# A change to a kernel

A Trainium2 kernel in raw Bass. Each change is traced through the code before it is run; then its result is given, and at the end why.

## The inputs

From the reference program:

~~~python
D_MODEL = 1024
BATCH = 1
SEQ = 256
DEPTH = 2
CHUNK = 64
Q_BLOCK = 128
EPS = 1e-6
MASK_VALUE = -1e30
TINY = 1e-30
H_A = 4
DK_A = D_MODEL // 16
DV_A = 2 * DK_A
ROT_DIM = DK_A // 4
ROPE_THETA = 500000.0
H_B = 4
DK_B = D_MODEL // 16
DV_B = D_MODEL // 16
C_WIDTH = D_MODEL // 4
CONV_WIDTH = 3
D_MIX = H_A * DV_A + H_B * DV_B + C_WIDTH
SPLIT_SIZES = (H_A * 2 * DK_A, H_A * 2 * DK_A, H_A * DV_A,
               H_B * DK_B, H_B * DK_B, H_B * DV_B, H_B * DV_B,
               C_WIDTH, C_WIDTH, C_WIDTH)
D_IN = H_A * (4 * DK_A + DV_A) + H_B * (2 * DK_B + 2 * DV_B) + 3 * C_WIDTH
N_GROUPS = 4
EXPERTS_PER_GROUP = 8
N_EXPERTS = N_GROUPS * EXPERTS_PER_GROUP
TOP_K_INNER = 2
D_EXPERT = D_MODEL // 2
MOE_BLOCK = 256
kernel_name = "hymba_style_hybrid_diffattn_hgrn2_shortconv_hmoe"
_drawn_inputs = setup_inputs
def setup_inputs(seed: int = 0) -> dict:
    key = jax.random.key(seed)
    ks = jax.random.split(key, 24)
    f32 = jnp.float32
    def nrm(k, shape, scale):
        return jax.random.normal(k, shape, f32) * scale
    def gain(k, shape):
        return 1.0 + 0.02 * jax.random.normal(k, shape, f32)
    x = jax.random.normal(ks[0], (BATCH, SEQ, D_MODEL), f32)
    offsets = jax.random.randint(ks[1], (BATCH, 1), 0, 64, dtype=jnp.int32) * CHUNK
    positions = (offsets + jnp.arange(SEQ, dtype=jnp.int32)[None, :]).astype(jnp.int32)
    return {
        "x": x,
        "positions": positions,
        "norm_mix_g": gain(ks[2], (DEPTH, D_MODEL)),
        "w_in": nrm(ks[3], (DEPTH, D_MODEL, D_IN), D_MODEL ** -0.5),
        "attn_q_norm_g": gain(ks[4], (DEPTH, DK_A)),
        "attn_k_norm_g": gain(ks[5], (DEPTH, DK_A)),
        "lambda_q1": nrm(ks[6], (DEPTH, DK_A), 0.1),
        "lambda_k1": nrm(ks[7], (DEPTH, DK_A), 0.1),
        "lambda_q2": nrm(ks[8], (DEPTH, DK_A), 0.1),
        "lambda_k2": nrm(ks[9], (DEPTH, DK_A), 0.1),
        "attn_subln_g": gain(ks[10], (DEPTH, DV_A)),
        "hgrn_lower_bounds": nrm(ks[11], (DEPTH, H_B * DK_B), 0.5),
        "hgrn_norm_g": gain(ks[12], (DEPTH, DV_B)),
        "conv_w": nrm(ks[13], (DEPTH, CONV_WIDTH, C_WIDTH), CONV_WIDTH ** -0.5),
        "w_out": nrm(ks[14], (DEPTH, D_MIX, D_MODEL), D_MIX ** -0.5),
        "norm_ffn_g": gain(ks[15], (DEPTH, D_MODEL)),
        "router_group_w": nrm(ks[16], (DEPTH, D_MODEL, N_GROUPS), D_MODEL ** -0.5),
        "router_group_b": nrm(ks[17], (DEPTH, N_GROUPS), 0.01),
        "router_expert_w": nrm(ks[18], (DEPTH, D_MODEL, N_EXPERTS), D_MODEL ** -0.5),
        "router_expert_b": nrm(ks[19], (DEPTH, N_EXPERTS), 0.01),
        "expert_w_gate": nrm(ks[20], (DEPTH, N_EXPERTS, D_MODEL, D_EXPERT), D_MODEL ** -0.5),
        "expert_w_up": nrm(ks[21], (DEPTH, N_EXPERTS, D_MODEL, D_EXPERT), D_MODEL ** -0.5),
        "expert_w_down": nrm(ks[22], (DEPTH, N_EXPERTS, D_EXPERT, D_MODEL), D_EXPERT ** -0.5),
    }
def setup_inputs(seed=0):
    import zlib
    import numpy as np
    out = dict(_drawn_inputs(seed))
    spreads = {}
    factors = {'attn_k_norm_g': 2.931,
     'hgrn_lower_bounds': 2.819,
     'hgrn_norm_g': 4.457,
     'router_group_b': 14.993,
     'router_expert_b': 10.726,
     'lambda_q2': 3.245,
     'attn_subln_g': 3.07,
     'norm_ffn_g': 3.719}
    for name, (base, spread) in spreads.items():
        noise = np.random.default_rng([zlib.crc32(name.encode()), seed]).standard_normal(out[name].shape)
        drawn = base * np.exp(spread * noise) if base else spread * noise
        out[name] = __import__('jax').numpy.asarray(drawn.astype(out[name].dtype))
    for name, factor in factors.items():
        out[name] = (out[name] * factor).astype(out[name].dtype)
    return out
~~~

## The kernel

This version passes the check below. Parts that the changes do not touch are left out, as marked.

~~~python
import math
from contextlib import ExitStack
import numpy as np
import concourse.bass as bass
from concourse import mybir
F32 = mybir.dt.float32
I32 = mybir.dt.int32
U32 = mybir.dt.uint32
ALU = mybir.AluOpType
ACT = mybir.ActivationFunctionType
AX = mybir.AxisListType.X
ds = bass.ds
P = 128
CONSTS = 45
IDENT_MADE = 13
# ... lines 16 to 24 stand in the diff
        self.sem, self.per, self.credit = sem, per, credit
    def after(self, turn, n):
        return turn * self.per + (n + self.credit)
class Chain:
    def __init__(self, signal, turn):
        self.own, self.turn, self.sem, self.n = signal, turn, signal.sem, 0
    def step(self):
        self.n += 1
        return self.sem
    def last(self):
        return self.own.after(self.turn, self.n)
    def end(self):
        assert self.n == self.own.per, (self.sem, self.n, self.own.per)
def hybrid_trunk(nc, a, out):
    DEPTH, D = a["norm_mix_g"].shape
    SEQ = a["x"].shape[1]
    D_IN = a["w_in"].shape[2]
    TI = SEQ // P
    KT = D // P
    DK = a["attn_q_norm_g"].shape[1]
    DV = a["attn_subln_g"].shape[1]
    HA = 4
    HC = 2 * HA
# ... lines 48 to 53 left out
    NE = a["router_expert_w"].shape[2]
# ... lines 55 to 60 left out
    UG = 4
    GROUPS = NE // UG
# ... lines 63 to 71 left out
    with ctx:
        def sb(name, shape, dt=F32):
            return ctx.enter_context(nc.sbuf_tensor(name, shape, dt))
        def sig(name, per, credit=0):
            return Signal(ctx.enter_context(nc.semaphore(name)), per, credit)
# ... lines 77 to 82 left out
        before = sb("before", [P, P])
        ones = sb("ones", [P, P])
        iota = sb("iota", [P, P])
# ... lines 86 to 96 left out
        gffn = sb("gffn", [P, DEPTH, KT])
# ... lines 98 to 117 left out
        bq, bf, aq, cbT, ccT, cxT = u[:, 0, :], u[:, 1, :], u[:, 2:6, :], u[:, 10, :], u[:, 11, :], u[:, 12, :]
# ... lines 119 to 130 left out
        sel = u[:, 6, 0:TI * P].rearrange("p (i c) -> p i c", i=TI)
# ... lines 132 to 161 left out
        ssq, rstd = col(0, 2), col(4, 2)
# ... lines 163 to 168 left out
        codes, gates = col(128, 4), col(132, 4)
# ... lines 170 to 191 left out
        bank = [psum[:, i, :] for i in range(8)]
        c_aq, c_ak, c_av, c_bq, c_bi, c_cb, c_cx = 0, 512, 1024, 1536, 2048, 2560, 3072
        assert c_cx + CW == D_IN
        SECTIONS = [(c_aq, 512, 3), (c_bq, 512, 4), (c_ak, 512, 5), (c_bi, 512, 0), (c_cb, 512, 1), (c_av, 512, 2),
                    (c_cx, 256, AHEAD)]
        AQ, B, AK, BI, C, AV, CX = range(7)
# ... lines 198 to 204 stand in the diff
        QKT_BANKS = ((7, 5), (7, 6))
        SCORE_BANKS = ((5, 3), (3, 5, 6, 7))
        WT_BANK, PV_BANK, OB_BANK = (1, 3, 0), (4, 5), 7
# ... lines 208 to 214 left out
        PLACES = FIRST + SECOND + LATER * (GROUPS - 3) + LAST[0:UG - 1] + [LAST[UG - 1][0:1]]
# ... lines 216 to 232 left out
        def loads(s, i):
            if s in (IN_HT, IN_ROWS, ASIDE):
                return ROW_LOADS if s == IN_ROWS else 1
            before = sum(s == at for _, _, at in SECTIONS) + sum(s == at for at in WOUT)
# ... lines 237 to 252 left out
        seed_ps = sig("seed_ps", 4)
        gate_ps, tail_half, tail_ps = sig("gate_ps", 1), sig("tail_half", 4), sig("tail_ps", TI)
# ... lines 255 to 261 stand in the diff
        z_diff, z_exp, z_ok = sig("z_diff", 8), sig("z_exp", 8), sig("z_ok", 8)
        lev_ps, lev_sb = sig("lev_ps", 9), sig("lev_sb", 9)
        qk_sq, qk_ok = sig("qk_sq", 2), sig("qk_ok", 2)
# ... lines 265 to 273 left out
        conv_ok, lam_sum, lam_exp = sig("conv_ok", 1), sig("lam_sum", 0), sig("lam_exp", 0)
        restart_ok, cleared, rows_read = sig("restart_ok", 2), sig("cleared", 2), sig("rows_read", 1)
        op_ps, x_mixed = sig("op_ps", 4), sig("x_mixed", 4)
# ... lines 277 to 282 stand in the diff
                self.gat_ok = sig(t + "gat_ok", 1)
                self.sel_ok, self.gath_ps, self.xg_ok = sig(t + "sel_ok", 1), sig(t + "gath_ps", 2), sig(t + "xg_ok", 2)
                self.gat_ps, self.gat_sb = sig(t + "gat_ps", 1), sig(t + "gat_sb", 1)
# ... lines 286 to 289 left out
        main = Experts("m_", ring_full)
        last_dve = sig("last_dve", DVE_LAST)
# ... lines 292 to 296 left out
        GU_BANK = (4, 6)
        SUM_BANK = (0, 1, 2, 3)
        LAST_GU = (6, 7)
        def settle(e):
            e.sem_inc(settled.sem, 1)
# ... lines 302 to 323 left out
        def _(e):
# ... lines 325 to 356 left out
            e.dma_start(gffn[:, :, :], by_feature("norm_ffn_g")).then_inc(router_in.sem, 16)
# ... lines 358 to 363 left out
            for l in range(DEPTH):
# ... lines 365 to 372 left out
                def half_down(dst, s, ex, half):
                    src = a["expert_w_down"][l:l + 1, ds(ex, 1)].rearrange("l e (p j) n -> p (l e j) n", p=P)
                    e.dma_start(dst, src[:, 2 * half:2 * half + 2, :]).then_inc(ring_full[s].sem, 16)
# ... lines 376 to 383 left out
                if l:
                    e.wait_ge(main.gu_ps.sem, main.gu_ps.after(first, -2))
                    first_section(l)
                    mixer_section(l, 1)
                    e.wait_ge(main.ye_ps.sem, main.ye_ps.after(first, -2))
                    mixer_section(l, 2)
                    e.wait_ge(main.gu_ps.sem, main.gu_ps.after(first, -1))
# ... lines 391 to 399 left out
                e.wait_ge(proj_ps.sem, proj_ps.after(l, projected("aq1")))
                part(ring_full, place(l, FIRST[0][0]), 0, 0)
                e.wait_ge(proj_ps.sem, proj_ps.after(l, projected("bf")))
                part(ring_full, place(l, FIRST[3][0]), 3, 0)
                e.wait_ge(proj_ps.sem, proj_ps.after(l, projected("ak1")))
# ... lines 405 to 410 left out
                e.wait_ge(proj_ps.sem, proj_ps.after(l, projected("cx")))
                part(ring_full, place(l, FIRST[1][1]), 1, 1)
                e.wait_ge(proj_ps.sem, proj_ps.after(l, projected("av1")))
# ... lines 414 to 490 left out
        def _(e):
# ... lines 492 to 500 left out
            def gates_and_convolution(e, l):
# ... lines 502 to 504 left out
                cb, cc, cx = (t.rearrange("p (c t) -> p c t", c=2) for t in (cbT, ccT, cxT))
                e.wait_ge(row_sb.sem, row_sb.after(l, 1))
                e.wait_ge(proj_sb.sem, proj_sb.after(l, evicted("cc")))
# ... lines 508 to 510 left out
                e.wait_ge(proj_sb.sem, proj_sb.after(l, evicted("cb")))
                G.tensor_tensor(cb, cb, by_token, ALU.mult).then_inc(conv_scaled.sem, 1)
                e.wait_ge(proj_sb.sem, proj_sb.after(l, evicted("cx")))
# ... lines 514 to 566 left out
            nc.gpsimd.iota(thr_grp, [[UG, MAXX // UG]], base=0, channel_multiplier=0, allow_small_or_imprecise_dtypes=True).then_inc(made.step(), 1)
# ... lines 568 to 576 left out
            for l in range(DEPTH):
                cleared_buffers(e, l)
                gates_and_convolution(e, l)
                if l < DEPTH - 1:
                    again = Chain(masks_again, l)
                    e.wait_ge(main.gu_ps.sem, main.gu_ps.after(l * GROUPS, 1))
# ... lines 583 to 585 left out
        def _(e):
            T = nc.tensor
            for S in (main, extra):
                e.sem_inc(S.gu_ps.sem, 2)
                e.sem_inc(S.ye_ps.sem, 2)
# ... lines 591 to 594 left out
            def keep_warm(turns, b):
                for n in range(turns):
                    T.matmul(bank[b][:, :], ident[:, :], h[:, 0, 0:4, :], start=True, stop=True)
            def transposed_rows(i, rows):
                for half in range(2):
                    for k in range(4):
                        last = T.transpose(bank[2 * i + half][:, k * P:k * P + P], rows[:, 4 * half + k, :], ident[:, :])
                    last.then_inc(ht_ps.sem, 1)
# ... lines 603 to 610 left out
            def gathered(S, turn):
                e.wait_ge(S.sel_ok.sem, S.sel_ok.after(turn, 1))
                for half in range(2):
                    for k in range(4):
                        for i in range(TI):
                            last = T.matmul(bank[GU_BANK[half]][:, k * P:k * P + P], h[:, i, 4 * half + k, :], sel[:, i, :],
                                            start=(i == 0), stop=(i == TI - 1))
                    last.then_inc(S.gath_ps.sem, 1)
            def last_experts(l, turn, slots, loaded):
# ... lines 620 to 668 left out
                def last_scatter(t, q, final):
                    rows = slice(CAP * q, CAP * q + CAP)
                    return T.matmul(bank[SUM_BANK[2 * t + q // 2]][:, q % 2 * 2 * P:q % 2 * 2 * P + 2 * P], spreadT[rows, t * P:t * P + P],
# ... lines 672 to 674 left out
                for n, (t, q) in enumerate(((0, 1), (0, 3), (1, 0), (1, 2))):
                    e.wait_ge(tail_half.sem, tail_half.after(l, n + 1))
                    last = last_scatter(t, q, True)
# ... lines 678 to 689 stand in the diff
                e.wait_ge(S.ye_act.sem, S.ye_act.after(turn, 4))
                e.wait_ge(S.ye_dve.sem, S.ye_dve.after(turn, 4))
                for n in range(4):
                    i, half = n // 2, n % 2
                    T.matmul(bank[SUM_BANK[n]][:, :], gatT[:, i * P:i * P + P], ye[:, half * 512:half * 512 + 512],
                             start=False, stop=False).then_inc(S.scat_ps.sem, 1)
            def expert_units(S, turn, order, slots, loaded, first_group=False):
                for part, i in order:
                    sg, su, sd = slots[i]
                    if part == "up":
                        e.wait_ge(S.full[sg].sem, loaded(sg, i))
                        e.wait_ge(S.full[su].sem, loaded(su, i))
                        if first_group and i < 2:
                            halves = [[slot(s)[:, k * 512:k * 512 + 512] for k in range(KT)] if s != IN_ROWS else up_rows for s in (sg, su)]
                            for part in range(2):
                                for k in range(KT):
                                    if i == 0 and part == 0 and k % 4 == 0:
                                        e.wait_ge(S.xg_ok.sem, S.xg_ok.after(turn, 1 + k // 4))
                                    for j in range(4):
                                        last = T.matmul(bank[GU_BANK[i]][CAP * j:CAP * j + CAP, P * part:P * part + P],
# ... lines 710 to 735 left out
            for l in range(DEPTH):
# ... lines 737 to 756 left out
                def rows_out(name):
                    e.wait_ge(proj_sb.sem, proj_sb.after(l, evicted(name)))
# ... lines 759 to 819 left out
                e.wait_ge(ht_sb.sem, ht_sb.after(l, 1))
                c0, width, s = SECTIONS[AQ]
                Waq = ring[:, place(l, s), 0:KT * width].rearrange("p (k n) -> p k n", k=KT)
                for k in range(KT):
                    if k == KT // 2:
                        e.wait_ge(ht_sb.sem, ht_sb.after(l, 2))
# ... lines 826 to 831 left out
                    last = T.matmul(bank[PROJ_BANK["aq0"]][:, :], hT[:, k, 0:P], Waq[:, k, :], start=(k == 0), stop=(k == KT - 1))
                last.then_inc(proj_ps.sem, 1)
                e.wait_ge(rstd_ok.sem, rstd_ok.after(l, 1))
                for i in range(TI):
                    last = T.matmul(bank[6][:, i * P:i * P + P], ones[:, :], diag[:, i, :], start=True, stop=True)
                last.then_inc(row_ps.sem, 1)
                e.wait_ge(ht_sb.sem, ht_sb.after(l, 4))
                project_rows(Waq, "aq1")
                W = section(B)
                project_columns(W, "bq", 0)
                if l == 0:
                    e.wait_ge(rows_in.sem, 32)
                    T.transpose(bank[0][:, 0:DEPTH * 8], prow, ident[0:DEPTH * 8, 0:DEPTH * 8]).then_inc(pro_pe.sem, 1)
                e.wait_ge(row_sb.sem, row_sb.after(l, 1))
                project_columns(W, "bf", 1)
                W = section(AK)
                rows_out("aq0")
                project_rows(W, "ak0")
# ... lines 850 to 856 stand in the diff
                project_columns(Wc, "cc", 1)
                rows_out("bi0")
                e.wait_ge(qkt_sb.sem, qkt_sb.after(l, 2))
# ... lines 860 to 862 left out
                project_rows(Wav, "av0")
                level_out(0)
                qk_transposes(1)
                rows_out("cc")
# ... lines 867 to 870 left out
                project_columns(Wc, "cb", 0)
# ... lines 872 to 931 left out
                def router_logits(i):
                    if i == 0:
                        e.wait_ge(router_in.sem, 16 * (1 + 4 * DEPTH))
                    for k in range(KT):
                        if k % 4 == 0:
                            e.wait_ge(ht_sb.sem, ht_sb.after(l, 5 + 2 * i + k // 4))
                        last = T.matmul(bank[4][:, i * 64:i * 64 + NE + NG], hT[:, k, i * P:i * P + P], wr[:, l, k, :],
# ... lines 939 to 950 left out
                for n in range(4):
                    T.matmul(bank[SUM_BANK[n]][:, :], ident[:, :], x[:, n // 2, n % 2 * 512:n % 2 * 512 + 512],
                             start=True, stop=False).then_inc(seed_ps.sem, 1)
                e.wait_ge(picks_ok.sem, picks_ok.after(l, 1))
                T.matmul(bank[5][:, 0:TI * NE], before[:, :], picks[:, :, :], start=True, stop=False)
                T.matmul(bank[5][:, NE:2 * NE], ones[:, :], picks[:, 0, :], start=False, stop=True).then_inc(rank_ps.sem, 1)
# ... lines 957 to 969 stand in the diff
                    experts(main, l * GROUPS + g, IN_TURN, later, turn_loaded(g))
                count, prior = extra_groups(e, l)
                with e.If(count > 0):
                    with e.Fori(0, count) as t:
                        e.wait_ge(main.scat_ps.sem, main.scat_ps.after(l * GROUPS + GROUPS - 1, 0))
                        experts(extra, prior + t, IN_TURN, later, lambda s, i: xring_full[s].after(prior + t, 16 * (i // 2 + 1)))
                last_experts(l, l * GROUPS + GROUPS - 1, final, unit_loaded(GROUPS - 1))
        @block.scalar
        def _(e):
            A = nc.scalar.activation
            def experts(S, turn, order):
# ... lines 981 to 983 left out
                A(gatT, bank[7][:, TI * P:2 * TI * P], ACT.Copy).then_inc(S.gat_sb.sem, 1)
                expert_units(S, turn, order[ahead:])
            def last_experts(l, turn):
                S, i = main, UG - 1
                e.wait_ge(S.gat_ps.sem, S.gat_ps.after(turn, 1))
                A(gat_both, bank[7][:, :], ACT.Copy).then_inc(S.gat_sb.sem, 1)
                expert_units(S, turn, LAST_TURN)
                e.wait_ge(gate_ps.sem, gate_ps.after(l, 1))
                A(sil[i % 2], bank[LAST_GU[0]][:, 0:P], ACT.Exp, scale=-1.0).then_inc(S.gu_exp.sem, 1)
                e.wait_ge(S.ye_ps.sem, S.ye_ps.after(turn, UG))
                A(ye_last[0:P // 2, :], bank[5][0:P // 2, 0:2 * P], ACT.Copy).then_inc(S.ye_act.sem, 1)
                for t in range(TI):
                    e.wait_ge(tail_ps.sem, tail_ps.after(l, t + 1))
                    A(x[:, t, 512:1024], bank[SUM_BANK[2 * t + 1]][:, :], ACT.Copy).then_inc(taken_act.sem, 1)
            def expert_units(S, turn, order):
                for part, i in order:
                    if part == "up":
                        e.wait_ge(S.gu_ps.sem, S.gu_ps.after(turn, i + 1))
                        A(sil[i % 2], bank[GU_BANK[i % 2]][:, 0:P], ACT.Exp, scale=-1.0).then_inc(S.gu_exp.sem, 1)
# ... lines 1003 to 1007 left out
            for l in range(DEPTH):
                def row_squares(n, i):
                    if n:
                        e.wait_ge(sums_ok.sem, sums_ok.after(l, n))
                    A(x_junk, x[:, i, :], ACT.Square, accum_out=ssq[:, i:i + 1]).then_inc(sums_ok.sem, 1)
                def copy_out(name):
                    e.wait_ge(proj_ps.sem, proj_ps.after(l, projected(name)))
                    dst, src = u[:, ROW_OF[name], :], bank[PROJ_BANK[name]][:, :]
                    if name in ("cb", "cc", "cx"):
                        A(dst, src, ACT.Copy).then_inc(proj_sb.sem, 1)
                    else:
                        i = int(name[2])
                        A(dst, src, ACT.Copy, scale=rstd[:, i:i + 1]).then_inc(proj_sb.sem, 1)
                def decays(n):
# ... lines 1022 to 1025 left out
                    if n == 8:
# ... lines 1027 to 1029 left out
                        A(zv[:, :, 3, :], dv[:, :, 3, :], ACT.Exp).then_inc(z_exp.sem, 1)
# ... lines 1031 to 1033 left out
                    A(zv[:, :, 1, :], (gv if LEVELS[n] == CHUNK else dv)[:, :, 1, :], ACT.Exp).then_inc(z_exp.sem, 1)
                def qk_squares(i):
                    e.wait_ge(proj_sb.sem, proj_sb.after(l, evicted(("ak0", "ak1")[i])))
                    if i:
                        e.wait_ge(qk_ok.sem, qk_ok.after(l, 1))
                    A(smf[:, 0:2 * 512].rearrange("p (j n) -> p j n", j=2), qk[:, :, i, :], ACT.Square).then_inc(qk_sq.sem, 1)
                def qkt_out(i):
                    for j in range(2):
                        e.wait_ge(qkt_ps.sem, qkt_ps.after(l, 2 * i + j + 1))
                        A(qkT[:, HA * j:HA * j + HA, i * P:i * P + P], bank[QKT_BANKS[i][j]][:, :].rearrange("p (h c) -> p h c", h=HA),
                          ACT.Copy).then_inc(qkt_sb.sem, 1)
                def softmax_exp(i):
# ... lines 1046 to 1049 left out
                    for m in range(HC):
                        at, o = (m // HA, m % HA * n) if i == 0 else (m // 2, m % 2 * n)
                        last = A(sm[:, m, 0:n], bank[SCORE_BANKS[i][at]][:, o:o + n], ACT.Exp, bias=negmax[:, i * HC + m:i * HC + m + 1],
                                 scale=DK ** -0.5, accum_out=denom[:, i * HC + m:i * HC + m + 1])
                    last.then_inc(exp_ok.sem, 1)
                def wt_out(n):
                    e.wait_ge(wt_ps.sem, wt_ps.after(l, n + 1))
                    A(wT[:, 4 * n:4 * n + 4, :], bank[WT_BANK[n]][:, :].rearrange("p (h c) -> p h c", h=4), ACT.Copy).then_inc(wt_sb.sem, 1)
# ... lines 1058 to 1069 left out
                A(rstd_row[:, :], bank[6][:, 0:SEQ], ACT.Copy).then_inc(row_sb.sem, 1)
                copy_out("aq0")
                copy_out("aq1")
                if l == 0:
                    e.wait_ge(pro_dve.sem, 1)
                    A(sinb[:, :, :], ang.rearrange("p (i n) -> p i n", i=TI), ACT.Sin)
                    A(cosb[:, :, :], angc.rearrange("p (i n) -> p i n", i=TI), ACT.Sin).then_inc(pro_act.sem, 1)
                    e.wait_ge(pro_dve.sem, 3)
                    A(lbt, lbt, ACT.Exp).then_inc(pro_act.sem, 1)
                e.wait_ge(cols_sb.sem, cols_sb.after(l, 1))
                A(hg[:, Z0_, :], bq, ACT.Exp, scale=-1.0).then_inc(hg_act.sem, 1)
                e.wait_ge(hg_dve.sem, hg_dve.after(l, 1))
                A(hg[:, Z0_ + 1, :], hg[:, D_, :], ACT.Exp, scale=-1.0).then_inc(hg_act.sem, 1)
# ... lines 1083 to 1087 left out
                A(hg[:, Z0_, :], hg[:, Z0_, :], ACT.Ln, scale=1.0 / LN_CUT).then_inc(hg_act.sem, 1)
                if l == 0:
                    e.wait_ge(lam_sum.sem, 1)
                    A(lam_e, lam_s, ACT.Exp).then_inc(lam_exp.sem, 1)
# ... lines 1092 to 1113 left out
                e.wait_ge(proj_sb.sem, proj_sb.after(l, evicted("bi1")))
                e.wait_ge(z_exp.sem, z_exp.after(l, 8))
                A(egate.rearrange("p (i n) -> p i n", i=TI), bib[:, :, HB * DB:2 * HB * DB], ACT.Exp, scale=-1.0).then_inc(gate_exp.sem, 1)
# ... lines 1117 to 1120 left out
                for back, tap in ((0, cxT), (1, bq), (2, bf)):
                    for ct in range(2):
                        w = 4 + 2 * (2 - back) + ct
                        last = A(tap[:, ct * SEQ:ct * SEQ + SEQ], ccT[:, ct * SEQ:ct * SEQ + SEQ], ACT.Copy, scale=table[:, l, w:w + 1])
                last.then_inc(taps_ok.sem, 1)
                def oat_out(i):
                    e.wait_ge(oat_ps.sem, oat_ps.after(l, i + 1))
                    A(mixT[:, 0:4, i * P:i * P + P], bank[OAT_BANK[i]][:, :].rearrange("p (h c) -> p h c", h=4), ACT.Copy).then_inc(oat_sb.sem, 1)
                oat_out(0)
                e.wait_ge(ob_ps.sem, ob_ps.after(l, 1))
                for m in range(TI * HB):
                    last = A(ob_junk[:, m, :], bank[OB_BANK][:, m * DB:m * DB + DB], ACT.Square, accum_out=ob_ms[:, m:m + 1])
                last.then_inc(ob_sq.sem, 1)
                oa_squares(1)
                e.wait_ge(obt_ps.sem, obt_ps.after(l, 1))
                A(mixT[:, 4:6, :], bank[OBT_BANK][:, :].rearrange("p (c t) -> p c t", c=2), ACT.Copy).then_inc(obt_sb.sem, 1)
                oat_out(1)
# ... lines 1138 to 1144 stand in the diff
                last.then_inc(exp_g.sem, 1)
                e.wait_ge(top_e.sem, top_e.after(l, 1))
                A(edif, edif, ACT.Exp).then_inc(exp_e.sem, 1)
                experts(main, l * GROUPS, OVERLAPPED)
                with e.Fori(1, GROUPS - 1) as g:
                    experts(main, l * GROUPS + g, IN_TURN)
                count, prior = extra_groups(e, l)
                with e.If(count > 0):
                    with e.Fori(0, count) as t:
                        e.wait_ge(main.scat_ps.sem, main.scat_ps.after(l * GROUPS + GROUPS - 1, 0))
                        experts(extra, prior + t, IN_TURN)
                last_experts(l, l * GROUPS + GROUPS - 1)
        @block.vector
        def _(e):
            V = nc.vector
            TT, TS, STT = V.tensor_tensor, V.tensor_scalar, V.scalar_tensor_tensor
            for S in (main, extra):
                e.sem_inc(S.dve.sem, 1)
            prologue, prol = Chain(pro_dve, 0), Chain(dve_p, 0)
            def lower_bounds():
# ... lines 1165 to 1184 left out
                TS(table[:, :, HP:2 * HP], table[:, :, 0:HP], -1.0, 1.0, ALU.mult, ALU.add).then_inc(prol.step(), 1)
                V.tensor_copy(table[:, :, 4:10], pcol[:, DEPTH * HP:DEPTH * 8].rearrange("p (l j) -> p l j", l=DEPTH)).then_inc(prol.step(), 1)
                e.wait_ge(prol.sem, prol.last())
            def rotations():
# ... lines 1189 to 1200 left out
                for _ in range(2):
                    TS(turn_n, ang, 1.0 / (2 * math.pi), 12582912.0, ALU.mult, ALU.add).then_inc(prol.step(), 1)
                    e.wait_ge(prol.sem, prol.last())
                    TS(turn_n, turn_n, -12582912.0, None, ALU.add).then_inc(prol.step(), 1)
                    e.wait_ge(prol.sem, prol.last())
                    for part in parts:
                        STT(ang, turn_n, -part, ang, ALU.mult, ALU.add).then_inc(prol.step(), 1)
                        e.wait_ge(prol.sem, prol.last())
                PI = 3.1415925
                TS(angc, ang, math.pi / 2, None, ALU.add).then_inc(prol.step(), 1)
                TS(ang, ang, PI, -PI, ALU.min, ALU.max).then_inc(prol.step(), 1)
                e.wait_ge(prol.sem, prol.last())
                TS(turn_n, angc, math.pi, -2 * math.pi, ALU.is_gt, ALU.mult).then_inc(prol.step(), 1)
# ... lines 1214 to 1216 left out
                TS(angc, angc, PI, -PI, ALU.min, ALU.max).then_inc(prologue.step(), 1)
# ... lines 1218 to 1223 left out
            def last_experts(l, turn):
                S, i, c = main, UG - 1, Chain(last_dve, l)
                e.wait_ge(main.dve.sem, main.dve.after(l * (GROUPS - 1) + GROUPS - 2, DVE_G))
                gathered(S, turn, codes, l, c, None, None, True)
# ... lines 1228 to 1230 left out
                TS(r, sil[i % 2], 1.0, None, ALU.add).then_inc(c.step(), 1)
# ... lines 1232 to 1244 left out
                    e.wait_ge(tail_ps.sem, tail_ps.after(l, t + 1))
                    V.tensor_copy(x[:, t, 0:512], bank[SUM_BANK[2 * t]][:, :]).then_inc(taken_dve.sem, 1)
# ... lines 1247 to 1261 stand in the diff
                    TS(other[:, i, :], iota[:, :], codes[:, TI + i:TI + i + 1], gates[:, TI + i:TI + i + 1], ALU.is_equal, ALU.mult).then_inc(c.step(), 1)
                e.wait_ge(c.sem, c.last())
                if spread_too:
                    TT(gat, gat, other, ALU.add).then_inc(c.step(), 1)
                    e.wait_ge(c.sem, c.last())
                    for i in range(TI):
                        last = V.tensor_copy(spread[:, i, :].rearrange("p (q s) -> p q s", q=4),
                                             gat[:, i, CAP * (UG - 1):CAP * UG].unsqueeze(1).to_broadcast([P, 4, CAP]))
                        last.then_inc(S.gat_ok.sem if i else c.step(), 1)
                else:
                    TT(gat, gat, other, ALU.add).then_inc(S.gat_ok.sem, 1)
                TS(codes, codes, -float(UG * CAP), None, ALU.add).then_inc(c.step(), 1)
                for half in range(2):
                    e.wait_ge(S.gath_ps.sem, S.gath_ps.after(turn, half + 1))
                    TT(xg[:, 4 * half:4 * half + 4, :], bank[GU_BANK[half]][:, :].rearrange("p (k c) -> p k c", k=4),
                       gffn[:, l, 4 * half:4 * half + 4].unsqueeze(2).to_broadcast([P, 4, P]), ALU.mult).then_inc(S.xg_ok.sem, 1)
                if meanwhile:
                    meanwhile()
            def expert_units(S, turn, order, c):
                for part, i in order:
                    if part == "up":
                        gu, r = bank[GU_BANK[i % 2]], silr[i % 2]
                        e.wait_ge(S.gu_exp.sem, S.gu_exp.after(turn, i + 1))
                        TS(r, sil[i % 2], 1.0, None, ALU.add).then_inc(c.step(), 1)
# ... lines 1286 to 1295 left out
                    e.wait_ge(S.ye_ps.sem, S.ye_ps.after(turn, i + 1))
                    for q in range(2, 4):
                        last = V.tensor_copy(ye[CAP * i:CAP * i + CAP, 2 * P * q:2 * P * q + 2 * P], bank[5][CAP * q:CAP * q + CAP, 0:2 * P])
# ... lines 1299 to 1305 stand in the diff
                    if plus:
                        STT(v, sums, 1.0 / n, plus[0], ALU.mult, ALU.add).then_inc(c.step(), 1)
                        STT(vh, sums, -0.5 / n, plus[1], ALU.mult, ALU.add).then_inc(c.step(), 1)
                    else:
                        TS(v, sums, 1.0 / n, EPS, ALU.mult, ALU.add).then_inc(c.step(), 1)
                        TS(vh, sums, -0.5 / n, -0.5 * EPS, ALU.mult, ALU.add).then_inc(c.step(), 1)
                    if other:
# ... lines 1313 to 1319 stand in the diff
                        if m == 1:
                            STT(w, dst, vh, dst, ALU.mult, ALU.mult).then_inc(c.step(), 1)
                        else:
                            TT(w, dst, dst, ALU.mult).then_inc(c.step(), 1)
# ... lines 1324 to 1330 stand in the diff
                    e.wait_ge(ht_ps.sem, ht_ps.after(l, n + 1))
                    TT(hT[:, 4 * half:4 * half + 4, i * P:i * P + P], bank[n % 4][:, :].rearrange("p (k c) -> p k c", k=4),
                       gain[:, l, 4 * half:4 * half + 4].unsqueeze(2).to_broadcast([P, 4, P]), ALU.mult).then_inc(ht_sb.sem, 1)
                def mixer_norm():
# ... lines 1335 to 1337 left out
                    for n in range(2):
                        take_transposed(n, gmix)
                    e.wait_ge(sums_ok.sem, sums_ok.after(l, 2))
                    rsqrt(rstd, ssq, D)
                    for i in range(TI):
                        last = TS(diag[:, i, :], ident[:, :], rstd[:, i:i + 1], None, ALU.mult)
                        last.then_inc(rstd_ok.sem if i else c.step(), 1)
                    for n in range(2, 4):
                        take_transposed(n, gmix)
                def take_columns(name, dst):
                    e.wait_ge(proj_ps.sem, proj_ps.after(l, projected(name)))
                    TT(dst.rearrange("p (c t) -> p c t", c=2), bank[PROJ_BANK[name]][:, :].rearrange("p (c t) -> p c t", c=2),
                       rstd_row[:, :].unsqueeze(1).to_broadcast([P, 2, SEQ]), ALU.mult).then_inc(cols_sb.sem, 1)
                def residual(i):
                    for half in range(2):
                        e.wait_ge(op_ps.sem, op_ps.after(l, 2 * i + half + 1))
                        xs = x[:, i, half * 512:half * 512 + 512]
                        TT(xs, bank[2 * i + half][:, :], xs, ALU.add).then_inc(x_mixed.sem, 1)
                def parameters():
# ... lines 1357 to 1362 left out
                    TS(subs, table[:, :, 10], -1.0, 1.0, ALU.mult, ALU.add).then_inc(prol.step(), 1)
                    e.wait_ge(prol.sem, prol.last())
                    V.tensor_reduce(lam_s, prod.rearrange("p a l n -> p (a l) n"), AX, ALU.add).then_inc(lam_sum.sem, 1)
                    for n in range(DEPTH):
                        TS(subg[:, n, :], subg[:, n, :], subs[:, n:n + 1], None, ALU.mult).then_inc(prol.step(), 1)
                def hgrn_inputs():
# ... lines 1369 to 1372 left out
                    TS(A0, A0, 1.0, None, ALU.add).then_inc(c.step(), 1)
# ... lines 1374 to 1377 left out
                    TS(Dt, bf, -80.0, None, ALU.max).then_inc(hg_dve.sem, 1)
                    e.wait_ge(c.sem, c.last())
                    TT(Q, bq, A0, ALU.mult).then_inc(rows_read.sem, 1)
                    e.wait_ge(hg_act.sem, hg_act.after(l, 2))
                    e.wait_ge(rows_read.sem, rows_read.after(l, 1))
                    TS(A0, A1, 1.0, None, ALU.add).then_inc(c.step(), 1)
# ... lines 1384 to 1387 left out
                    for p in range(HP):
                        s = slice(p * SEQ, p * SEQ + SEQ)
                        TS(Dt[:, s], A0[:, s], table[:, l, HP + p:HP + p + 1], table[:, l, p:p + 1], ALU.mult, ALU.add).then_inc(c.step(), 1)
                    e.wait_ge(c.sem, c.last())
                    TS(G, Dt, LN_CUT, None, ALU.max).then_inc(c.step(), 1)
                    TS(A0, Dt, TINY, LN_CUT, ALU.max, ALU.min).then_inc(hg_dve.sem, 1)
# ... lines 1394 to 1484 left out
                def softmax_max(i):
# ... lines 1486 to 1497 left out
                    TS(nm, nm, -DK ** -0.5, None, ALU.mult).then_inc(max_ok.sem, 1)
                def attention_weights(i):
# ... lines 1500 to 1503 left out
                    STT(oa_eps[:, i * HA:i * HA + HA], d1, EPS, d1, ALU.mult, ALU.mult).then_inc(c.step(), 1)
                    STT(oa_epsh[:, i * HA:i * HA + HA], d1, -0.5 * EPS, d1, ALU.mult, ALU.mult).then_inc(c.step(), 1)
                    e.wait_ge(c.sem, c.last())
                    STT(r, r, nlam[:, l:l + 1], d1, ALU.mult, ALU.mult).then_inc(c.step(), 1)
# ... lines 1508 to 1576 left out
                rsqrt(ob_rs, ob_ms, DB)
# ... lines 1578 to 1584 left out
                TT(ob, ob, egate, ALU.mult).then_inc(ob_ok.sem, 1)
                oa_finish(1)
                for i in range(TI):
# ... lines 1588 to 1594 stand in the diff
                V.memset(lg[:, :, NE + NG:NE + 8], -3.0e38).then_inc(c.step(), 1)
                for i in range(TI):
                    STT(lg[:, i, 0:NE + NG], logits[:, i, 0:NE + NG], rstd[:, i:i + 1], rb[:, l, :], ALU.mult, ALU.add).then_inc(c.step(), 1)
# ... lines 1598 to 1605 left out
                TS(nmg, mg[:, :, 0], -1.0, None, ALU.mult).then_inc(top_g.sem, 1)
                e.wait_ge(c.sem, c.last())
                TT(pen, iota[:, 0:NG].unsqueeze(1).to_broadcast([P, TI, NG]), idx[:, 0:TI, 0:1].to_broadcast([P, TI, NG]), ALU.not_equal).then_inc(c.step(), 1)
# ... lines 1609 to 1611 left out
                STT(emv, pen.unsqueeze(3).to_broadcast([P, TI, NG, EPG]), -1.0e30, lge, ALU.mult, ALU.add).then_inc(c.step(), 1)
# ... lines 1613 to 1622 left out
                for j in range(NK):
                    TT(oh[:, j * TI:j * TI + TI, :], iota[:, 0:NE].unsqueeze(1).to_broadcast([P, TI, NE]),
                       idx[:, TI:2 * TI, j:j + 1].to_broadcast([P, TI, NE]), ALU.is_equal).then_inc(c.step(), 1)
# ... lines 1626 to 1635 left out
                STT(codes, eidf, float(CAP), rank4, ALU.mult, ALU.add).then_inc(c.step(), 1)
                TS(full4, rank4, float(CAP), NO_SLOT, ALU.is_ge, ALU.mult).then_inc(c.step(), 1)
                e.wait_ge(c.sem, c.last())
                TT(codes, codes, full4, ALU.add).then_inc(c.step(), 1)
                def gate_values():
                    e.wait_ge(exp_g.sem, exp_g.after(l, 1))
                    e.wait_ge(exp_e.sem, exp_e.after(l, 1))
                    TS(gates[:, TI:2 * TI], edif, 1.0, None, ALU.add).then_inc(c.step(), 1)
# ... lines 1644 to 1652 left out
                def extra_units():
                    TS(full4, rank4, float(CAP), NO_SLOT, ALU.is_lt, ALU.mult).then_inc(c.step(), 1)
# ... lines 1655 to 1665 left out
                    TS(fg4, thr_grp[0:1, :], upto[0:1, NE - 1:NE], None, ALU.is_lt).then_inc(c.step(), 1)
# ... lines 1667 to 1669 left out
                    for n in range(0, MAXX, HALFX):
                        TT(later, upto[0:1, :].unsqueeze(1).to_broadcast([1, HALFX, NE]),
                           iota[0:1, n:n + HALFX].unsqueeze(2).to_broadcast([1, HALFX, NE]), ALU.is_le).then_inc(c.step(), 1)
# ... lines 1673 to 1675 left out
                    TS(base4, base4, float(CAP), -float(CAP), ALU.mult, ALU.add).then_inc(c.step(), 1)
                    V.tensor_copy(xinfo[0:1, l:l + 1, 0:1], fgrp[0:1, 0:1].unsqueeze(1)).then_inc(c.step(), 1)
                    V.tensor_copy(xinfo[0:1, l:l + 1, 1:2], xsum[0:1, :].unsqueeze(1)).then_inc(c.step(), 1)
                    TS(xinfo[0:1, l:l + 1, 2:2 + MAXX], xe.unsqueeze(1), float(NE - 1), None, ALU.min).then_inc(c.step(), 1)
# ... lines 1680 to 1715 left out
~~~

## The check

Each version is built for the chip and then run in the instruction-level simulator with its race detector on. The run must end, and the outputs must be finite and agree with the reference within bounds. A version can fail by a data race, a semaphore race, a deadlock, NaN or inf, wrong values, a read of memory that it has not written, or a refusal by the build. The simulator fills memory that was never written with NaN and refuses most reads of bytes that still belong to an earlier tile.

## Change 1, to the kernel above

~~~diff
--- before.py
+++ after.py
@@ -16,9 +16,9 @@
 MASKS = 23
 ONES_MADE = 3
 WARM_UP = 8
-DVE_M = 219
-DVE_G = 25
-DVE_LAST = 27
+DVE_M = 217
+DVE_G = 24
+DVE_LAST = 26
 POOL_M = 2
 class Signal:
     def __init__(self, sem, per, credit=0):
@@ -198,7 +198,7 @@
         WOUT = (1, 0)
         PROJECTED = ("aq0", "aq1", "bq", "bf", "ak0", "ak1", "bi0", "cc", "av0", "cb", "bi1", "cx", "av1")
         BY_COLUMNS = ("bq", "bf")
-        PROJ_BANK = dict(aq0=7, bq=5, bf=6, ak0=7, ak1=6, aq1=4, bi0=6, cc=4, av0=2, cb=0, bi1=2, cx=1, av1=5)
+        PROJ_BANK = dict(aq0=7, bq=5, bf=6, ak0=7, ak1=6, aq1=4, bi0=2, cc=4, av0=2, cb=0, bi1=2, cx=1, av1=5)
         ROW_OF = dict(aq0=2, aq1=3, ak0=4, ak1=5, av0=6, av1=7, bi0=8, bi1=9, cb=10, cc=11, cx=12)
         LEVEL_BANK = (None, 4, 1, 4, 0, 7, 6, 7)
         ENDS_BANKS = ((7, 6), (6, 4))
@@ -255,7 +255,7 @@
         taken_dve, taken_act = sig("taken_dve", TI), sig("taken_act", TI)
         xring_full = [sig(f"xring_full{i}", 32) for i in range(R)]
         dve_m = sig("dve_m", DVE_M)
-        sums_ok, h_ok, ht_ps, ht_sb = sig("sums_ok", 4), sig("h_ok", 2), sig("ht_ps", 8), sig("ht_sb", 8)
+        sums_ok, h_ok, rstd_mixed, ht_ps, ht_sb = sig("sums_ok", 4), sig("h_ok", 2), sig("rstd_mixed", TI), sig("ht_ps", 8), sig("ht_sb", 8)
         rstd_ok, row_ps, row_sb = sig("rstd_ok", 1), sig("row_ps", 1), sig("row_sb", 1)
         proj_ps, cols_sb, proj_sb = sig("proj_ps", 13), sig("cols_sb", 2), sig("proj_sb", 11)
         hg_dve, hg_act, hg_qk = sig("hg_dve", 2), sig("hg_act", 3), sig("hg_qk", 1)
@@ -277,6 +277,7 @@
         log_ps, top_g, exp_g = sig("log_ps", 1), sig("top_g", 1), sig("exp_g", 1)
         top_e, exp_e, picks_ok = sig("top_e", 1), sig("exp_e", 1), sig("picks_ok", 1)
         rank_ps, count_ps, routed = sig("rank_ps", 1), sig("count_ps", 1), sig("routed", 1)
+        sel_first = sig("sel_first", 1)
         class Experts:
             def __init__(self, t, full):
                 self.dve = sig(t + "dve", DVE_G, 1)
@@ -678,12 +679,12 @@
                     if q in (2, 3):
                         last.then_inc(tail_ps.sem, 1)
             def experts(S, turn, order, slots, loaded):
-                gathered(S, turn)
                 if order is OVERLAPPED:
                     expert_units(S, turn, order[0:2], slots, loaded, True)
                     gate_transposes(S, turn)
                     expert_units(S, turn, order[2:], slots, loaded, True)
                 else:
+                    gathered(S, turn)
                     gate_transposes(S, turn)
                     expert_units(S, turn, order, slots, loaded)
                 e.wait_ge(S.gat_sb.sem, S.gat_sb.after(turn, 1))
@@ -850,7 +851,6 @@
                 e.wait_ge(cols_sb.sem, cols_sb.after(l, 2))
                 project_rows(W, "ak1")
                 Wbi = section(BI)
-                rows_out("ak1")
                 project_rows(Wbi, "bi0")
                 qk_transposes(0)
                 Wc = section(C)
@@ -957,13 +957,23 @@
                 T.matmul(bank[7][:, 0:NE], ones[:, :], picks[:, 0, :], start=True, stop=False)
                 T.matmul(bank[7][:, 0:NE], ones[:, :], picks[:, 1, :], start=False, stop=True).then_inc(count_ps.sem, 1)
                 e.wait_ge(h_ok.sem, h_ok.after(l, 1))
-                keep_warm(2, 6)
+                keep_warm(1, 6)
                 first, second, later, final = ([placed(l, slots) for slots in group] for group in (FIRST, SECOND_ODD if l % 2 else SECOND, LATER, LAST))
                 def unit_loaded(g):
                     return lambda s, i: ring_full[s].after(l, 16 * loads(place(l, s), g * UG + i))
                 def turn_loaded(g):
                     return lambda s, i: ring_full[s].after(l, 16 * (loads(place(l, s), 2 * UG - 1) + i // 2 - 3)) + g * 32
                 e.wait_ge(h_ok.sem, h_ok.after(l, 2))
+                e.wait_ge(sel_first.sem, sel_first.after(l, 1))
+                for i in range(TI):
+                    if i:
+                        e.wait_ge(main.sel_ok.sem, main.sel_ok.after(l * GROUPS, 1))
+                    for half in range(2):
+                        for k in range(4):
+                            last = T.matmul(bank[GU_BANK[half]][:, k * P:k * P + P], h[:, i, 4 * half + k, :], sel[:, i, :],
+                                            start=(i == 0 and k == 0), stop=(i == TI - 1 and k == 3))
+                        if i == TI - 1:
+                            last.then_inc(main.gath_ps.sem, 1)
                 experts(main, l * GROUPS, OVERLAPPED, first, unit_loaded(0))
                 experts(main, l * GROUPS + 1, IN_TURN, second, unit_loaded(1))
                 with e.Fori(2, GROUPS - 1) as g:
@@ -1138,7 +1148,9 @@
                 for i in range(TI):
                     e.wait_ge(x_mixed.sem, x_mixed.after(l, 2 * i + 2))
                     row_squares(TI + i, i)
-                    A(h[:, i, :, :], x[:, i, :].rearrange("p (c k) -> p k c", k=KT), ACT.Copy).then_inc(h_ok.sem, 1)
+                for i in range(TI):
+                    e.wait_ge(rstd_mixed.sem, rstd_mixed.after(l, i + 1))
+                    A(h[:, i, :, :], x[:, i, :].rearrange("p (c k) -> p k c", k=KT), ACT.Copy, scale=rstd[:, i:i + 1]).then_inc(h_ok.sem, 1)
                 e.wait_ge(top_g.sem, top_g.after(l, 1))
                 for i in range(TI):
                     last = A(rjunk[:, i, :], lg[:, i, NE:NE + NG], ACT.Exp, bias=nmg[:, i:i + 1], accum_out=expsum[:, i:i + 1])
@@ -1247,15 +1259,24 @@
                 c.end()
             def gathered(S, turn, codes, l, c, meanwhile=None, prepare=None, spread_too=False):
                 other = gtmp_first if prepare else gtmp
-                for i in range(TI):
-                    TS(sel[:, i, :], iota[:, :], codes[:, i:i + 1], rstd[:, i:i + 1], ALU.is_equal, ALU.mult).then_inc(c.step(), 1)
-                for i in range(TI):
-                    TS(other[:, i, :], iota[:, :], codes[:, TI + i:TI + i + 1], rstd[:, i:i + 1], ALU.is_equal, ALU.mult).then_inc(c.step(), 1)
-                e.wait_ge(c.sem, c.last())
-                TT(sel, sel, other, ALU.add).then_inc(S.sel_ok.sem, 1)
+                def first_pick(i):
+                    TS(sel[:, i, :], iota[:, :], codes[:, i:i + 1], None, ALU.is_equal).then_inc(c.step(), 1)
+                def both_picks(i):
+                    e.wait_ge(c.sem, c.last())
+                    return STT(sel[:, i, :], iota[:, :], codes[:, TI + i:TI + i + 1], sel[:, i, :], ALU.is_equal, ALU.add)
+                first_pick(0)
+                if prepare:
+                    both_picks(0).then_inc(sel_first.sem, 1)
+                    first_pick(1)
+                else:
+                    first_pick(1)
+                    both_picks(0).then_inc(c.step(), 1)
+                both_picks(1).then_inc(S.sel_ok.sem, 1)
                 e.wait_ge(S.sel_ok.sem, S.sel_ok.after(turn, 1))
                 if prepare:
+                    e.wait_ge(sel_first.sem, sel_first.after(l, 1))
                     prepare()
+                    e.sem_inc(c.step(), 1)
                 for i in range(TI):
                     TS(gat[:, i, :], iota[:, :], codes[:, i:i + 1], gates[:, i:i + 1], ALU.is_equal, ALU.mult).then_inc(c.step(), 1)
                 for i in range(TI):
@@ -1299,7 +1320,7 @@
                     last.then_inc(S.ye_dve.sem, 1)
             for l in range(DEPTH):
                 c = Chain(dve_m, l)
-                def rsqrt(dst, sums, n, between=(), plus=None):
+                def rsqrt(dst, sums, n, between=(), plus=None, done=None):
                     other = list(between)
                     m = sums.shape[1]
                     v, vh, w = rs_v[:, 0:m], rs_h[:, 0:m], rs_w[:, 0:m]
@@ -1313,7 +1334,7 @@
                         other.pop(0)()
                     e.wait_ge(c.sem, c.last())
                     TS(dst.bitcast(I32), v.bitcast(I32), -0.5, float(0x5F3759DF), ALU.mult, ALU.add).then_inc(c.step(), 1)
-                    for _ in range(3):
+                    for step in range(3):
                         if other:
                             other.pop(0)()
                         e.wait_ge(c.sem, c.last())
@@ -1324,7 +1345,8 @@
                             e.wait_ge(c.sem, c.last())
                             TT(w, w, vh, ALU.mult).then_inc(c.step(), 1)
                         e.wait_ge(c.sem, c.last())
-                        STT(dst, w, 1.5, dst, ALU.add, ALU.mult).then_inc(c.step(), 1)
+                        last = STT(dst, w, 1.5, dst, ALU.add, ALU.mult)
+                        last.then_inc(done.sem if done and step == 2 else c.step(), 1)
                     e.wait_ge(c.sem, c.last())
                 def take_transposed(n, gain):
                     i, half = n % 4 // 2, n % 2
@@ -1588,7 +1610,8 @@
                     residual(i)
                     e.wait_ge(sums_ok.sem, sums_ok.after(l, 2 + i + 1))
                     rsqrt(rstd[:, i:i + 1], ssq[:, i:i + 1], D,
-                          [lambda n=4 + 2 * i + half: take_transposed(n, gffn) for half in range(2)])
+                          [lambda n=4 + 2 * i + half: take_transposed(n, gffn) for half in range(2)], done=rstd_mixed)
+                    e.wait_ge(rstd_mixed.sem, rstd_mixed.after(l, i + 1))
                 e.wait_ge(router_in.sem, 16 * (1 + 4 * DEPTH))
                 e.wait_ge(log_ps.sem, log_ps.after(l, 1))
                 logits = bank[4][:, 0:TI * 64].rearrange("p (i n) -> p i n", i=TI)
~~~

### Trace

**Step 1. The hunks in order.**
- Constants: `DVE_M` 219→217, `DVE_G` 25→24, `DVE_LAST` 27→26.
- `PROJ_BANK`: `bi0` goes from bank 6 to bank 2.
- New signals: `rstd_mixed` (per 2) and `sel_first` (per 1).
- Tensor `experts`: `gathered` now runs only for orders other than `OVERLAPPED`.
- Tensor projections: `rows_out("ak1")` before `bi0` is removed.
- Tensor routing: `keep_warm` shrinks to one turn. The first group's gather is written out row by row into banks 4 and 6, waiting on `sel_first` and then `sel_ok`.
- Scalar: both row squares come first, then both `h` copies, scaled by `rstd` and waiting on `rstd_mixed`.
- Vector `gathered`: `sel` becomes one-hot without `rstd`, built in place by `STT`, with a padding `sem_inc`.
- Vector `rsqrt`: takes `done`, and the router norm passes `rstd_mixed` and waits on it.

**Step 2. Do the chain counts match?** The old `gathered` made 2+2=4 steps before `sel_ok`.
- Without `prepare`, the new one makes `first_pick(0)`, `first_pick(1)` and `both_picks(0)`, which is 3.
- With `prepare` it makes two picks plus `e.sem_inc(c.step(), 1)`, also 3.

Both are one fewer, so 25→24 and 27→26 hold. `rsqrt` with `done` diverts one increment per call. It is called for i=0 and i=1, so 219→217 holds. `Chain.end` should not fire.

**Step 3. Can the padding `sem_inc` cause a semaphore race?** It is a sequencer action, so it might run ahead of datapath work. `both_picks(1)` waits for `c.last()` with n=2, so both first picks have finished. The `sel_ok` wait then covers `both_picks(1)`. The increment moves the count from 2 to 3 with nothing of this chain in flight. The following `gat` steps are waited on as a full total. `gate_values` closes over the layer's `dve_m` chain, a different semaphore. No wait can be met early.

**Step 4. Same-engine order on `sel`.** With `prepare`:
- `first_pick(0)` makes n=1, `both_picks(0)` waits for 1 and increments `sel_first`.
- `first_pick(1)` writes other columns and makes n=2, then `both_picks(1)` waits for 2.

Without it, `both_picks(0)` waits for 2 and makes 3, and `both_picks(1)` waits for 3. So `sel_ok` implies that both rows are complete. `TS(codes, codes, ...)` overwrites `codes` later; its readers are covered by the `sel_ok` wait, the added `sel_first` wait in the prepared case, and the chain wait after the `gat` steps.

Overwriting `sel` in the next turn follows this turn's two `gath_ps` waits on the vector engine, so the tensor engine has finished reading it. The `STT` takes `iota`, a [P,1] scalar and `sel`, all in SBUF from partition 0. The Trainium skill's VectorE page warns about two SBUF inputs that start in different quadrants; these start in the same one.

**Step 5. `gtmp` and `gtmp_first`.** The first write to `other` now comes after `prepare()` instead of before it. The previous turn increments `gat_ok` with or after its `TT(gat, gat, other)`. The tensor engine's gate transposes consume it ahead of the down projections, whose `ye_ps` the vector engine waits for. The exact wait inside `gate_transposes` is not printed. The move only delays the write, so it narrows nothing.

**Step 6. The first gather on the tensor engine.** For layer 0 it waits `h_ok`≥2 and `sel_first`≥1. At i=0, bank 4 gets k=0 with start, then k=1..3 without; bank 6 likewise. The PSUM page says start clears the bits of the whole bank, so k=1..3 overwrite clear columns. At i=1, after `sel_ok`≥1, every column has its bit set and accumulates. The last write of each bank carries stop, and `gath_ps` gets 1 after bank 4 and 2 after bank 6. The vector engine reads bank 4 at 1 while the tensor engine writes bank 6, which is another bank. For layer 1 the turn is 8, and `sel_ok.after(8, 1)` is 9, matching eight turns in layer 0.

Could bank 4 still hold logits being read? The `STT(lg...)` readers are on the vector chain, and later `e.wait_ge(c.sem, c.last())` lines come before the codes, well ahead of `sel_first`. Bank 6 was last written by `keep_warm` on the same engine. `experts` for `OVERLAPPED` no longer gathers, so `gath_ps` is not doubled.

**Step 7. Is `sel_first` always incremented?** It needs the group 0 call to pass `prepare`. That call lies in lines left out. `gtmp_first if prepare` and `gate_values` defined per layer fit the first group, and the equal `DVE_G` for both branches fits too.

**Step 8. Deadlock through `rstd_mixed`?** Scalar: squares 0 wait `x_mixed`≥2, squares 1 wait `x_mixed`≥4, then the copies wait `rstd_mixed` 1 and 2. Vector: residual 0, `sums_ok` 3, `rsqrt`, whose interleaved `take_transposed(4)` and `(5)` wait on `ht_ps`. If the tensor engine transposed `h` here, this would be a cycle. The tensor engine's first need for `h_ok` 1 is printed after the router counts, at `keep_warm`, and `h_ok` 2 later still, which would be redundant had the transposes waited on `h`. The logits also still get `rstd[:, i:i + 1]` in `STT(lg...)`, fitting unscaled transposes of `x`. The call itself is left out. With `x` as source there is no cycle: `rstd_mixed` 1 comes, residual 1 runs, `sums_ok` 4 follows, then `rstd_mixed` 2.

**Step 9. Visibility of `rstd`.** The final `STT` increments `done`, so the chain wait in `rsqrt` does not cover it. The added `e.wait_ge(rstd_mixed.sem, rstd_mixed.after(l, i + 1))` does, before the logits use it and before scratch is reused. Scalar reads `rstd` only after the same signal. The next layer's rewrite of `rstd` follows that layer's `sums_ok`, which scalar raises after these copies.

**Step 10. Values.** Before: sum of h·(onehot·rstd). Now: (x·rstd) gathered by a one-hot. These are equal up to rounding. The two picks are distinct experts, so their slots differ and the sum stays 0 or 1. All later groups and `extra` use the same scaled `h` and unscaled `sel`. The residual seeds use `x`, untouched.

**Step 11. `bi0` in bank 2.** Bank 2 last held a row-1 transpose, and `ht_sb.after(l, 4)` is waited for before `aq1`. Afterwards `av0` reuses bank 2, and `rows_out("bi0")` stands before it. `bi1` follows `av0` in the same bank as before.

What else did `rows_out("ak1")` guard? Bank 4 for `cc` held `aq1`. Scalar evicts `aq1` before `ak0`, and `qk_transposes(0)` needs normalised row 0, which depends on `ak0`'s eviction and stands before `cc`. Its wait is left out. Bank 7 in `QKT_BANKS[0]` needs that same eviction. Bank 6 is next used by `level(0)`, after `rows_out("bi0")`, whose count covers `ak1`. Bank 5 is covered by `cols_sb` 2.

**Step 12. Weighing.** No printed line gives a fault. The riskiest new access is the first gather's write of bank 4 and read of `sel[:, 0, :]` before `sel_ok`; `e.wait_ge(sel_first.sem, sel_first.after(l, 1))` closes it. What remains is the left-out `qk_transposes` wait and aliases of `h`. The forecast is a pass.

Verdict before the run: it passes the check (chance of passing: 83 in 100).

### Result

The version passed the check. It also gave the right result on a Trainium2 chip.

## Why change 1 passed

A near version deadlocked:

~~~text
DeadlockException: Deadlock detected!
simulate(): machine quiescent with 46 timeline(s) still parked — deadlock:
  core 0 I-135: parked on SemWait { wait: SyncWait { sync_type: semaphore, id: 222, ant_name: Some("m_gu_ps"), wait_mode: sem_ge_imm, wait_value: Some(7), wait_reg: None }, receive_overhead_ns: 0 }
  core 0 I-1586: parked on SemWait { wait: SyncWait { sync_type: semaphore, id: 217, ant_name: Some("m_sel_ok"), wait_mode: sem_ge_imm, wait_value: Some(2), wait_reg: None }, receive_overhead_ns: 29 }
[cut]
~~~

From that version to this one:

~~~diff
--- before.py
+++ after.py
@@ -1262,15 +1262,15 @@
                 def first_pick(i):
                     TS(sel[:, i, :], iota[:, :], codes[:, i:i + 1], None, ALU.is_equal).then_inc(c.step(), 1)
-                def both_picks(i, done):
-                    e.wait_ge(c.sem, c.last())
-                    STT(sel[:, i, :], iota[:, :], codes[:, TI + i:TI + i + 1], sel[:, i, :], ALU.is_equal, ALU.add).then_inc(done, 1)
+                def both_picks(i):
+                    e.wait_ge(c.sem, c.last())
+                    return STT(sel[:, i, :], iota[:, :], codes[:, TI + i:TI + i + 1], sel[:, i, :], ALU.is_equal, ALU.add)
                 first_pick(0)
                 if prepare:
-                    both_picks(0, sel_first.sem)
+                    both_picks(0).then_inc(sel_first.sem, 1)
                     first_pick(1)
                 else:
                     first_pick(1)
-                    both_picks(0, c.step())
-                both_picks(1, S.sel_ok.sem)
+                    both_picks(0).then_inc(c.step(), 1)
+                both_picks(1).then_inc(S.sel_ok.sem, 1)
                 e.wait_ge(S.sel_ok.sem, S.sel_ok.after(turn, 1))
                 if prepare:
~~~

The easiest place to break is the ordinary branch of `gathered`, where the step number a wait uses depends on when `c.step()` is evaluated. The near version called `both_picks(0, c.step())`. Python evaluates the argument first, so the chain stood at 3 when `e.wait_ge(c.sem, c.last())` was traced inside. Only the two `first_pick` increments precede that wait; the third belongs to the `STT` behind it. The Vector queue therefore waits on itself.

The message agrees: `m_sel_ok` is parked at value 2, which is `after(1, 1)` with per 1. Turn 0 takes the `prepare` branch, whose argument `sel_first.sem` moves no count, and it got through; turn 1 never signals. The wait for `m_gu_ps` at 7 is likely for turn 1's own first unit (four per turn and the two increments given at the start: 4 + 1 + 2), starved behind it. The message excerpt does not print the Vector wait itself.

Here `both_picks(0).then_inc(c.step(), 1)` runs the function first: the wait is traced at 2, then the step makes 3 and rides on the returned `STT`. `both_picks(1)` then waits for 3, which that `STT` supplies. The rule comes from the code: of the increments made in the same pass, a chain wait on the chain's own engine may count only those traced before it.

The trace in hindsight. The forecast was right. Step 4 decided it: in the ordinary branch "`both_picks(0)` waits for 2 and makes 3", which is exactly the value the near version got wrong. It did not remark that this rests on the argument's evaluation after the call. The counts of 3 per `gathered`, 217, and 9 for `sel_ok` in layer 1 recount correctly. Step 5 rested on the left-out body of `gate_transposes`, step 7 on the left-out call with `prepare`, step 8 on the left-out transpose calls, and step 11 on the left-out wait in `qk_transposes`. The pass settles the deadlock doubts of steps 7 and 8 and, in the simulator, the bank reuse of step 11; the right result on the chip is reported separately.

To carry over. When a helper traces a wait on a chain's current count and its caller supplies the next step of the same chain, check whether the step is taken before or after the wait is traced, in each branch separately.
